# A change to a kernel

A Trainium2 kernel in Tile. Each change is traced through the code before it is run; then its result is given, and at the end why.

## The inputs

From the reference program:

~~~python
D_MODEL = 1024
BATCH = 1
SEQ = 256
DEPTH = 2
HEAD_DIM = 64
GRID_W = 64
Q_BLOCK = 128
EPS = 1e-6
NEG_BIG = -1e30
F_MIN = 1e-6
A_HEADS = 6
A_KV_HEADS = 2
ROPE_THETA = 10000.0
B_HEADS = 4
B_KEY_DIM = 64
B_CHUNK = 64
C_HEADS = 6
C_KV_HEADS = 2
C_BRANCHES = ((128, 1), (512, 4), (2048, 16))
D_FF = 2816
CONV_W = 3
A_W = A_HEADS * HEAD_DIM
B_W = B_HEADS * HEAD_DIM
B_K = B_HEADS * B_KEY_DIM
C_W = C_HEADS * HEAD_DIM
MIX_W = A_W + B_W + C_W
SPLITS = (A_W, A_KV_HEADS * HEAD_DIM, A_KV_HEADS * HEAD_DIM,
          B_K, B_K, B_K, B_W, B_W,
          C_W, C_KV_HEADS * HEAD_DIM, C_KV_HEADS * HEAD_DIM)
IN_W = sum(SPLITS)
CONV_CH = 512
CONV_K = 3
FOX_HEADS = 8
FOX_WIDTH = FOX_HEADS * HEAD_DIM
EVEN_IN = 3 * CONV_CH + 3 * FOX_WIDTH + FOX_HEADS
NSA_GROUPS = 4
NSA_HPG = 4
NSA_HEADS = NSA_GROUPS * NSA_HPG
NSA_WIDTH = NSA_HEADS * HEAD_DIM
NSA_KV = NSA_GROUPS * HEAD_DIM
CMP_LEN = 32
CMP_STRIDE = 16
SLC_LEN = 64
SLC_TOPN = 16
WINDOW = 512
SLC_QCHUNK = 16
def setup_inputs(seed=0):
    out = dict(first_inputs(seed))
    for name, value in second_inputs(seed + 1).items():
        if name != "x":
            out[name + "_2"] = value
    return out
def setup_inputs(seed=0):
    import zlib
    import numpy as np
    out = dict(_drawn_inputs(seed))
    spreads = {}
    factors = {'norm_g': 4.089,
     'a_q_norm': 8.0,
     'a_k_norm': 8.0,
     'b_out_norm': 8.0,
     'c_q_norm': 8.0,
     'c_k_norm': 8.0,
     'conv_b': 5.767,
     'ada_b_2': 5.015,
     'norm_g_2': 2.739,
     'even_q_g_2': 56.248,
     'even_k_g_2': 56.525,
     'odd_b_gate_2': 64.0,
     'odd_q_g_2': 47.817,
     'odd_k_g_2': 43.206,
     'odd_cmp_pos_2': 50.295,
     'rel_table_2': 26.28,
     'even_b_f_2': 30.912,
     'odd_cmp_w1_2': 3.312,
     'odd_cmp_w2_2': 2.738,
     'peer_w_q_2': 3.102,
     'peer_keys_2': 3.149,
     'peer_u_2': 3.807,
     'peer_v_2': 3.122}
    for name, (base, spread) in spreads.items():
        noise = np.random.default_rng([zlib.crc32(name.encode()), seed]).standard_normal(out[name].shape)
        drawn = base * np.exp(spread * noise) if base else spread * noise
        out[name] = jnp.asarray(drawn.astype(out[name].dtype))
    for name, factor in factors.items():
        out[name] = (out[name] * factor).astype(out[name].dtype)
    return out
~~~

## The kernel

This version passes the check below. Parts that the changes do not touch are left out, as marked.

~~~python
from contextlib import ExitStack
import math
import numpy as np
import concourse.bass as bass
import concourse.tile as tile
from concourse import mybir
from concourse.masks import make_identity
F32 = mybir.dt.float32
F32R = mybir.dt.float32r
BF16 = mybir.dt.bfloat16
I32 = mybir.dt.int32
U32 = mybir.dt.uint32
U8 = mybir.dt.uint8
AF = mybir.ActivationFunctionType
OP = mybir.AluOpType
AX = mybir.AxisListType
PSUM = bass.MemoryType.PSUM
S = 256
D = 1024
NCH = 8
EPS = 1e-6
NEG = -1e30
NFF = 22
NE = 128
NH = 112
J_TOP = 72
J_W0 = 38
# ... lines 28 to 33 stand in the diff
    return np.ascontiguousarray(
        w.reshape(K // 128, 128, N // 128, 128).transpose(2, 1, 0, 3)
    ).reshape(N // 128, 128, (K // 128) * 128)
def _rows(w, per):
    K, N = w.shape
    return np.ascontiguousarray(
        w.reshape(K // 128 // per, per, 128, N).transpose(0, 2, 1, 3)
    ).reshape(K // 128 // per, 128, per * N)
def _cols(v):
    return v.reshape(-1, 128).T
def _hd(w, o, h):
    return w[:, o + 64 * h : o + 64 * h + 64]
def _dup(g):
    return np.concatenate([g, g])[:, None]
def _pad(v):
    out = np.zeros((128, 1), np.float32)
    out[: v.shape[0], 0] = v
    return out
def _first_w_in(w):
    parts = []
    for h in range(4):
        parts += [_hd(w, 896, h), _hd(w, 1152, h)]
    parts += [w[:, 640:896], w[:, 1664:1920]]
    for c in range(3):
        parts += [_hd(w, 0, c), _hd(w, 0, 3 + c)]
    parts += [w[:, 384:512]]
    for c in range(3):
        parts += [_hd(w, 1920, c), _hd(w, 1920, 3 + c)]
    parts += [w[:, 2304:2432]]
    v = np.concatenate([w[:, 512:640], w[:, 1408:1664], w[:, 2432:2560]], axis=1)
    return _blocks(np.concatenate(parts, axis=1)), _rows(v, 2)
def _first_w_out(w):
# ... lines 66 to 69 left out
    parts.append(w[384:640])
# ... lines 71 to 76 left out
def _even_w_in(w):
    parts = [w[:, 1536:2048], w[:, 2048:2560]]
    for j in range(4):
        for o in (512, 1024, 0):
            parts.append(w[:, o + j * 128 : o + j * 128 + 128])
# ... lines 82 to 87 left out
def _odd_w_in(w):
    parts = [w[:, 1024:1280], w[:, 1280:1536], w[:, 1536:1792], w[:, 2048:2304]]
    for h in _NSA_HEADS:
        parts.append(_hd(w, 0, h))
# ... lines 92 to 99 left out
def _vectors(i):
    cols = []
    at = [0]
    def put(name, a):
        a = np.ascontiguousarray(a, dtype=np.float32)
        assert a.shape[0] == 128
        VEC[name] = (at[0], a.shape[1])
        at[0] += a.shape[1]
        cols.append(a)
# ... lines 109 to 121 left out
    VEC["split"] = (at[0], 0)
    for l in range(2):
# ... lines 124 to 126 left out
        if l == 0:
            VEC["split"] = (VEC["split"][0], at[0])
# ... lines 129 to 140 left out
def _constants():
    c = {}
    sel = np.zeros((128, 12, 32), np.float32)
    for ch in range(12):
        sel[:64, ch, 2 * ch] = 1
        sel[64:, ch, 2 * ch + 1] = 1
    c["c_sel"] = sel.reshape(128, 384)
    c["c_selT"] = np.ascontiguousarray(sel.transpose(2, 1, 0)).reshape(32, 1536)
# ... lines 149 to 172 left out
    for lv in range(7):
        m = 1 << lv
        same = (a[:, None] // (2 * m)) == (a[None, :] // (2 * m))
        masks.append(same & ((a[:, None] // m) != (a[None, :] // m)))
# ... lines 177 to 185 left out
    oh = np.zeros((33, 384), np.float32)
    for k in range(384):
        if dist[k] >= 0:
            oh[bucket[k], k] = 1
        else:
            oh[32, k] = NEG
    c["c_rel"] = oh
# ... lines 193 to 199 left out
def _arrays(i):
# ... lines 201 to 204 left out
    for l in range(2):
        a[f"ada{l}"] = _ada(i["w_ada"][l])
        a[f"win{l}"], a[f"wv{l}"] = _first_w_in(i["w_in"][l])
        a[f"wout{l}"] = _first_w_out(i["w_out"][l])
        a[f"wup{l}"] = _ffn_up(i["w_up"][l])
        a[f"wdn{l}"] = _blocks(i["w_down"][l])
        a[f"ada{2 + l}"] = _ada(i["ada_w_2"][l])
        a[f"pwq{l}"] = _blocks(i["peer_w_q_2"][l])
        keys = i["peer_keys_2"][l]
        kt = np.zeros((128, 256), np.float32)
        kt[:64, :128] = keys[0].T
        kt[64:, 128:] = keys[1].T
        a[f"pk{l}"] = kt
        u = i["peer_u_2"][l].reshape(128, 128, 8, 128)
        a[f"pu{l}"] = np.ascontiguousarray(u.transpose(1, 3, 2, 0)).reshape(128, 128, 1024)
        a[f"pv{l}"] = np.ascontiguousarray(i["peer_v_2"][l].reshape(128, 128, 1024).transpose(1, 0, 2))
    a["ewin"], a["ewv"], a["ewf"] = _even_w_in(i["even_w_in_2"][0])
    a["ewout"] = _blocks(i["even_w_out_2"][0])
    a["owin"], a["owv"], a["owg"] = _odd_w_in(i["odd_w_in_2"][0])
    a["owout"] = _odd_w_out(i["odd_w_out_2"][0])
    w1 = i["odd_cmp_w1_2"][0].reshape(2, 16, 128, 64)
    a["ocw1"] = np.ascontiguousarray(w1.transpose(2, 0, 1, 3)).reshape(128, 2048)
    a["ocw2"] = np.ascontiguousarray(i["odd_cmp_w2_2"][0].transpose(1, 0, 2)).reshape(64, 128)
    a["rel"] = i["rel_table_2"]
    a["vecs"] = _vectors(i)
    a.update(_constants())
    return {k: np.ascontiguousarray(v) for k, v in a.items()}
class Prog:
    def __init__(self, tc, A, out, first=0, last=8):
        self.tc, self.nc, self.A, self.out = tc, tc.nc, A, out
        self.first, self.last = first, last
# ... lines 236 to 241 stand in the diff
        kw = {}
        if space is not None:
            kw["space"] = space
        if side is not None:
            kw["side"] = side
        return self.tc.tile_pool(name=name, bufs=bufs, reuse_waits="tile", **kw)
    def vec(self, name, k=None):
# ... lines 249 to 259 stand in the diff
        if (l // 2, self.wn) not in self.csil:
            t = self.csp.tile([128, 1024], F32, name="csil", tag="csil", bufs=1)
            nc.sync.dma_start(t, self.A[f"c{l // 2 + 1}"].to_broadcast([128, 1024]))
            nc.scalar.activation(t, t, AF.Silu)
            self.csil[l // 2, self.wn] = t
        if o == 0:
            self.mods[l] = self.cp.tile([128, 48], F32, name=f"mod{l}")
        raw = self.load(self.A[f"ada{l}"][o], [128, 1024])
        nc.vector.tensor_tensor_reduce(
            out=raw, in0=raw, in1=self.csil[l // 2, self.wn], scale=1.0, scalar=0.0,
            op0=OP.mult, op1=OP.add, accum_out=self.mods[l][:, o : o + 1])
    def need(self, l, k):
        while self.ada and self.ada[0] < (l, 8 * k + 8):
            self.ada_step()
    def split(self, raw, shape, tag="w"):
        nc = self.nc
        hi = self.wp.tile(shape, F32R, name="whi", tag="whi", bufs=self.wbufs[1])
        lo = self.wp.tile(shape, F32R, name="wlo", tag="wlo", bufs=self.wbufs[1])
        nc.scalar.copy(hi, raw)
        nc.vector.tensor_sub(lo, raw, hi)
        return hi, lo
    def weights(self, es, raw, parts):
        self.wn += 1
        self.wbufs = (raw, parts)
        self.wp = self.csp = es.enter_context(self.pool(name=f"wts{self.wn}", bufs=2))
    def load(self, src, shape):
        raw = self.wp.tile(shape, F32, name="raw", tag="raw", bufs=self.wbufs[0])
        self.nc.sync.dma_start(raw, src)
        return raw
    def psum(self, es, mm, att=0):
        self.pn = getattr(self, "pn", 0) + 1
        self.mm = es.enter_context(self.pool(name=f"mm{self.pn}", bufs=mm, space=PSUM))
        if att:
            self.at = es.enter_context(self.pool(name=f"at{self.pn}", bufs=att, space=PSUM))
    def bank(self):
        return self.mm.tile([128, 512], F32, name="mm", tag="mm")
    def bank2(self):
        return self.bank().rearrange("p (a b)->p a b", a=2)
    def behind(self, ins, prev):
        if prev is not None:
            self.tc.add_manual_dep(ins.ins, prev.ins.name,
                                   mybir.DependencyInfo(mybir.DependencyClass.NoSync, mybir.DependencyReason.DATA),
                                   reason="groups of one bank")
    def mm3(self, ps, w, x, start, stop):
        nc = self.nc
        (wh, wl), (xh, xl) = w, x
        a = nc.tensor.matmul(ps, wh, xh, start=start, stop=False)
        nc.tensor.matmul(ps, wh, xl, start=False, stop=False)
        return a, nc.tensor.matmul(ps, wl, xh, start=False, stop=stop)
    def gemm(self, w, blocks, x, consume, kc=8, early=False):
        blocks = list(blocks)
        if early and self.pre is not None:
            n = min(EARLY, len(blocks))
            self.gemm_early(w, blocks[:n], consume)
            blocks = blocks[n:]
        for b in blocks:
            p = self.bank()[:, 0:S]
            self.gemm_block(p, w, b, x, kc)
            consume(b, p)
    def gemm_block(self, p, w, b, x, kc):
        k = 0
        while k < kc:
            kn = min(8, kc - k)
            raw = self.load(w[b][:, k * 128 : (k + kn) * 128].rearrange("p (k n)->p k n", n=128), [128, kn, 128])
            wh, wl = self.split(raw, [128, kn, 128])
            for q in range(kn):
# ... lines 326 to 332 stand in the diff
        for b in blocks:
            p = self.bank()
            self.gemm_block(p[:, 0 : S + 2], w, b, xa, 8)
            t = self.sq.tile([128, S + 2], F32, name="ev", tag="ev", bufs=2)
            nc.vector.tensor_mul(t[:, 0:S], p[:, 0:S], y)
            nc.scalar.copy(t[:, S : S + 2], p[:, S : S + 2])
            nc.scalar.activation(t[:, 0:S], t[:, 0:S], AF.Identity, bias=t[:, S : S + 1])
            consume(b, t[:, 0:S])
    def gemm_v(self, w, hi, lo, V):
        nc = self.nc
        ps = [self.bank() for _ in range(2)]
        for i in range(4):
            raw = self.load(w[i].rearrange("p (k n)->p k n", n=512), [128, 2, 512])
            wh, wl = self.split(raw, [128, 2, 512])
            for q in range(2):
                k = 2 * i + q
# ... lines 349 to 355 stand in the diff
        self.mm3(ps, w, x, start, stop)
    def rsqrt(self, pool, src, P, N, inv_n, tag):
        nc = self.nc
        t = pool.tile([128, 3, N], F32, name=tag, tag=tag)
        v, y, u = (t[:P, k, :] for k in range(3))
        nc.scalar.activation(y, src, AF.Abs_reciprocal_sqrt, bias=self.eps[:P, 0:1], scale=inv_n)
        nc.vector.tensor_scalar(out=v, in0=src, scalar1=inv_n, scalar2=EPS, op0=OP.mult, op1=OP.add)
        nc.vector.scalar_tensor_tensor(out=u, in0=y, scalar=-0.5, in1=y, op0=OP.mult, op1=OP.mult)
        nc.vector.tensor_mul(u, u, v)
        nc.vector.scalar_tensor_tensor(out=y, in0=u, scalar=1.5, in1=y, op0=OP.add, op1=OP.mult)
        return y
    def open_scratch(self):
        self.ns = ExitStack()
        self.nn = getattr(self, "nn", 0) + 1
        self.sq = self.ns.enter_context(self.pool(name=f"np{self.nn}", bufs=1, side="right"))
        self.pairs[1] = tuple(self.sq.tile([128, NCH, S + 2], F32R, name=f"pair1{c}") for c in "hl")
    def close_scratch(self):
        self.ns.close()
    def open_x(self, es, src):
        self.xn = getattr(self, "xn", 0) + 1
        xp = es.enter_context(self.pool(name=f"x{self.xn}", bufs=1, side="right"))
        self.X = xp.tile([128, NCH, S], F32, name="X")
        self.nc.scalar.dma_start(self.X, src.rearrange("p (c t)->p c t", c=NCH))
    def mod_part(self, l, k):
        nc = self.nc
        self.need(l, k)
        t = self.cp.tile([128, 8], F32, name=f"mp{l}{k}")
        nc.vector.tensor_add(t, self.mods[l][:, 8 * k : 8 * k + 8], self.vec(f"ada_b{l}")[:, 8 * k : 8 * k + 8])
        if k in (1, 4):
            nc.vector.scalar_tensor_tensor(out=t, in0=t, scalar=1.0, in1=self.vec(f"ng{l}{k // 4}"),
                                           op0=OP.add, op1=OP.mult)
# ... lines 387 to 390 left out
    def prepare(self, l, which):
# ... lines 392 to 398 left out
        ps = self.ssp.tile([128, 512], F32, name="ss", tag="ss")
        self.ahead = (a, b, ps[:, 0:S], (hi, lo))
    def square(self, c):
        nc = self.nc
        sq = self.sq.tile([128, S], F32, name="sq", tag="sq", bufs=2)
        nc.scalar.activation(sq, self.X[:, c, :], AF.Square)
        nc.tensor.matmul(self.ahead[2], self.ones, sq, start=(c == 0), stop=(c == NCH - 1))
    def norm(self, l, which):
        nc = self.nc
        first = self.ahead is None
        if first:
            a = self.mod_part(l, 1 + 3 * which)
            b = self.mod_part(l, 0 + 3 * which)
            ps = self.ssp.tile([128, 512], F32, name="ss", tag="ss")
# ... lines 413 to 415 left out
        a, b, ss, xa = self.ahead
        self.ahead = None
        y = self.rsqrt(self.sq, ss, 128, S, 1.0 / D, "rs")
        hi, lo = self.h = self.pair(1 - which)
        for c in range(NCH):
            t = self.sq.tile([128, S], F32, name="sq", tag="sq", bufs=2)
# ... lines 422 to 427 left out
    def residual(self, gate, nxt=None):
        nc = self.nc
        if nxt is not None:
            self.prepare(*nxt)
        def consume(b, p):
            x = self.X[:, b, :]
            nc.vector.scalar_tensor_tensor(out=x, in0=p, scalar=gate[:, b : b + 1], in1=x, op0=OP.mult, op1=OP.add)
            if nxt is not None:
# ... lines 436 to 440 left out
        return consume
    def selectors(self, pool, n, nh):
        self.sel = pool.tile([128, n, nh], F32, name="sel")
        self.selT = pool.tile([nh, n, 128], F32, name="selT")
        self.nc.scalar.dma_start(self.sel, self.A["c_sel"].rearrange("p (a b)->p a b", b=32)[:, 0:n, 0:nh])
        self.nc.scalar.dma_start(self.selT, self.A["c_selT"].rearrange("p (a b)->p a b", b=128)[0:nh, 0:n, :])
    def head_ss(self, nh):
        ps = self.ssp.tile([128, 512], F32, name="ss", tag="ss")
        return ps[:nh, 0:S]
    def head_bc(self, rstd, nh, c):
        ps = self.mi.tile([128, 512], F32, name="mi", tag="mi")
        self.nc.tensor.matmul(ps[:, 0:S], self.selT[:nh, c, :], rstd, start=True, stop=True)
        return ps[:, 0:S]
    def probs_T(self, pool, P0, P1, causal):
        nc = self.nc
        pt = self.mi.tile([128, 2, S], F32, name="mi", tag="mi")
        T = pool.tile([128, 2, S], F32, name="PT", tag="PT", bufs=2)
        nc.tensor.transpose(pt[:, 0, 0:128], P0[:, 0:128], self.ident)
        nc.tensor.transpose(pt[:, 0, 128:256], P1[:, 0:128], self.ident)
        if not causal:
            nc.tensor.transpose(pt[:, 1, 0:128], P0[:, 128:256], self.ident)
        nc.tensor.transpose(pt[:, 1, 128:256], P1[:, 128:256], self.ident)
        if causal:
            nc.scalar.copy(T.rearrange("p a b->p (a b)")[:, 0:256], pt.rearrange("p a b->p (a b)")[:, 0:256])
            nc.scalar.copy(T[:, 1, 128:256], pt[:, 1, 128:256])
        else:
            nc.scalar.copy(T, pt)
        return T
    def split_o(self, p, hi, lo, c):
        nc = self.nc
        nc.scalar.copy(hi[:, c, :], p)
        nc.vector.tensor_sub(lo[:, c, :], p, hi[:, c, :])
    def mixers(self, l):
        tc, nc, A = self.tc, self.nc, self.A
        self.norm(l, 0)
# ... lines 476 to 482 stand in the diff
            nc.scalar.dma_start(rope, A["c_rope"].rearrange("p (a b)->p a b", a=2))
            nc.scalar.dma_start(dil, A["c_dil"].rearrange("p (a b)->p a b", a=6))
            levf = wk.tile([128, 8, 128], F32, name="Kt", tag="Kt")
            nc.scalar.dma_start(levf, A["c_lev"].rearrange("p (a b)->p a b", a=8))
            nc.gpsimd.tensor_copy(lev, levf)
            f = big.tile([128, 4, S], F32, name="f")
            q = big.tile([128, 4, S], F32, name="q")
# ... lines 490 to 496 stand in the diff
                if b < 4:
                    nc.scalar.activation(f[:, b, :], p, AF.Sigmoid)
                elif b < 6:
                    for e in range(2):
                        h = 2 * (b - 4) + e
                        src = p[64 * e : 64 * e + 64, :]
                        nc.scalar.copy(q[0:64, h, :], src)
                        nc.vector.tensor_copy(q[64:128, h, :], src)
                elif b < 8:
                    nc.scalar.activation(g[:, b - 6, :], p, AF.Silu)
                else:
                    c = b - 8
                    s = (self.vec(f"aqg{l}") if c < 3 else self.vec(f"akg{l}") if c == 3 else
                         cg if c < 7 else self.vec(f"ckg{l}"))
# ... lines 511 to 538 stand in the diff
                        kT = qg[off : off + 64, q0 + 3, :]
                        sp = self.at.tile([128, 2, S], F32, name="s", tag="s")
                        Pm = wk.tile([128, 2, S], F32, name="P", tag="P")
                        st = wk.tile([128, 8], F32, name="st", tag="st")
                        for qb in range(2):
                            nc.tensor.matmul(sp[:, qb, :], qT[:, qb * 128 : qb * 128 + 128], kT, start=True, stop=True)
                        if mixer == 0:
                            nc.vector.tensor_reduce(out=st[:, 0:2], in_=sp, op=OP.max, axis=AX.X)
                            nc.vector.tensor_scalar(out=st[:, 2:4], in0=st[:, 0:2], scalar1=-0.125, scalar2=None, op0=OP.mult)
                            for qb in range(2):
                                nc.scalar.activation(Pm[:, qb, :], sp[:, qb, :], AF.Exp, bias=st[:, 2 + qb : 3 + qb],
                                                     scale=0.125, accum_out=st[:, 4 + qb : 5 + qb])
                        else:
                            for qb in range(2):
                                nc.vector.tensor_tensor_reduce(
                                    out=Pm[:, qb, :], in0=sp[:, qb, :], in1=dil[:, h, 128 - 128 * qb : 384 - 128 * qb],
                                    scale=1.0, scalar=NEG, op0=OP.add, op1=OP.max, accum_out=st[:, qb : qb + 1])
                            nc.vector.tensor_scalar(out=st[:, 2:4], in0=st[:, 0:2], scalar1=-1.0, scalar2=None, op0=OP.mult)
                            for qb in range(2):
                                nc.scalar.activation(Pm[:, qb, :], Pm[:, qb, :], AF.Exp, bias=st[:, 2 + qb : 3 + qb],
                                                     accum_out=st[:, 4 + qb : 5 + qb])
                        nc.vector.reciprocal(st[:, 6:8], st[:, 4:6])
                        for qb in range(2):
                            nc.vector.tensor_scalar(out=Pm[:, qb, :], in0=Pm[:, qb, :], scalar1=st[:, 6 + qb : 7 + qb],
                                                    scalar2=None, op0=OP.mult)
                        T = self.probs_T(wk, Pm[:, 0, :], Pm[:, 1, :], False)
                        for kb in range(2):
# ... lines 566 to 571 stand in the diff
        nc = self.nc
        lb, oml = self.lower[l]
        if l > 0:
            for h in range(4):
                nc.vector.tensor_scalar(out=f[:, h, :], in0=f[:, h, :], scalar1=oml[:, h : h + 1],
                                        scalar2=lb[:, h : h + 1], op0=OP.mult, op1=OP.add)
        nc.vector.tensor_scalar(out=f, in0=f, scalar1=1e-6, scalar2=None, op0=OP.max)
        lo_, up = slice(0, 64), slice(64, 128)
        pre = big.tile([128, 4, S], F32, name="pre")
        suf = big.tile([128, 4, S], F32, name="suf")
        tots = [big.tile([128, 1024], F32, name="tot0"), big.tile([128, 512], F32, name="tot1")]
        kg = wk.tile([128, 4, S], F32, name="Kt", tag="Kt")
        flat = lambda a: a.rearrange("p h t->p (h t)")
        nc.scalar.activation(tots[0], flat(f), AF.Ln)
        nc.vector.tensor_scalar(out=f, in0=f, scalar1=-1.0, scalar2=1.0, op0=OP.mult, op1=OP.add)
        nc.vector.tensor_scalar(out=kg, in0=f, scalar1=1.2e-38, scalar2=None, op0=OP.max)
        nc.scalar.activation(pre[up], kg[up], AF.Ln)
        nc.scalar.activation(suf[lo_], kg[lo_], AF.Ln)
        nc.scalar.copy(flat(pre)[lo_], tots[0][lo_])
        nc.scalar.copy(flat(suf)[up], tots[0][up])
        at = big.tile([128, 2, 4, S], F32, name="attn")
        nc.gpsimd.memset(at, 0.0)
        Qs = [big.tile([128, 4, S], F32, name=f"Qt{i}") for i in range(2)]
        for t in Qs:
            nc.gpsimd.memset(t, 0.0)
        def score(Kt, Qt, lv):
            for sb in range(2):
                t = slice(sb * 128, sb * 128 + 128)
                ps = self.mi.tile([128, 4, 128], F32, name="mi", tag="mi")
                for h in range(4):
                    nc.tensor.matmul(ps[:, h, :], Kt[:, h, t], Qt[:, h, t], start=True, stop=True)
# ... lines 603 to 608 stand in the diff
            tot = tots[lv % 2][:, 0 : 2 * nb].rearrange("p (b two)->p b two", two=2)
            G = wk.tile([128, nb, m], F32, name="G", tag="G")
            Qt = Qs[lv % 2]
            Kt = wk.tile([128, 4, S], F32, name="Kt", tag="Kt")
            nc.gpsimd.memset(half(Kt, 1)[lo_], 0.0)
            nc.gpsimd.memset(half(Kt, 0)[up], 0.0)
            nc.scalar.activation(G[lo_], half(pre, 1)[lo_], AF.Exp)
            nc.scalar.activation(G[up], half(suf, 0)[up], AF.Exp)
            nc.scalar.activation(half(Kt, 0)[lo_], half(suf, 0)[lo_], AF.Exp)
            nc.scalar.activation(half(Kt, 1)[up], half(pre, 1)[up], AF.Exp)
            nc.vector.tensor_mul(half(Qt, 1)[lo_], half(q, 1)[lo_], G[lo_])
            nc.vector.tensor_mul(half(Qt, 0)[up], half(q, 0)[up], G[up])
            if lv < 7:
                nc.vector.tensor_add(half(pre, 1), half(pre, 1), tot[:, :, 0:1].to_broadcast([128, nb, m]))
                nc.vector.tensor_add(half(suf, 0), half(suf, 0), tot[:, :, 1:2].to_broadcast([128, nb, m]))
                nc.vector.tensor_add(tots[(lv + 1) % 2][:, 0:nb].unsqueeze(2), tot[:, :, 0:1], tot[:, :, 1:2])
                score(Kt, Qt, lv + 1)
            else:
                for sb, r in ((0, lo_), (1, up)):
                    ts = slice(sb * 128, sb * 128 + 128)
                    tt = slice(128 - sb * 128, 256 - sb * 128)
                    ps = self.mi.tile([128, 4, 128], F32, name="mi", tag="mi")
# ... lines 631 to 640 stand in the diff
                    nc.tensor.matmul(o[64 * e : 64 * e + 64, :], V[:, sb, 128 + 64 * h : 192 + 64 * h], at[:, sb, h, :],
# ... lines 642 to 653 stand in the diff
    def ffn(self, l):
        tc, nc, A = self.tc, self.nc, self.A
        self.norm(l, 1)
        with ExitStack() as es:
            big = es.enter_context(self.pool(name=f"ffn{l}", bufs=1))
            wk = es.enter_context(self.pool(name=f"fwk{l}", bufs=2))
            ah = big.tile([128, NFF, S], F32R, name="ah")
            al = big.tile([128, NFF, S], F32R, name="al")
            cw = [self.vec(f"cw{l}{k}") for k in range(3)]
            cb = self.vec(f"cb{l}")
            ys = {}
            def consume(b, p):
                j, e = b // 2, b % 2
                k = j + NFF * e
                y = wk.tile([128, S], F32, name="y", tag=f"y{e}")
                nc.scalar.activation(y, p, AF.Identity, scale=cw[1][:, k : k + 1], bias=cb[:, k : k + 1])
                nc.vector.scalar_tensor_tensor(out=y[:, 1:S], in0=p[:, 0 : S - 1], scalar=cw[0][:, k : k + 1],
                                               in1=y[:, 1:S], op0=OP.mult, op1=OP.add)
                nc.vector.scalar_tensor_tensor(out=y[:, 0 : S - 1], in0=p[:, 1:S], scalar=cw[2][:, k : k + 1],
                                               in1=y[:, 0 : S - 1], op0=OP.mult, op1=OP.add)
                ys[e] = y
                if e == 1:
                    a = ys[0]
                    nc.scalar.activation(a, a, AF.Silu)
                    nc.vector.tensor_mul(y, y, a)
                    nc.scalar.copy(ah[:, j, :], y)
                    nc.vector.tensor_sub(al[:, j, :], y, ah[:, j, :])
            self.gemm(A[f"wup{l}"], range(2 * NFF), self.h, consume, early=True)
            gate = self.mod_part(l, 5)
            self.gemm(A[f"wdn{l}"], range(8), (ah, al), self.residual(gate, (l + 1, 0) if l + 1 < self.last / 2 else None), kc=NFF)
    def even(self):
        tc, nc, A = self.tc, self.nc, self.A
        l = 2
        self.norm(l, 0)
        with ExitStack() as es:
            big = es.enter_context(self.pool(name="ev", bufs=1))
            wk = es.enter_context(self.pool(name="evw", bufs=2))
            self.selectors(big, 12, 24)
# ... lines 692 to 695 left out
            qg = big.tile([128, 8, S], F32, name="qg")
            V = big.tile([128, 2, 512], F32, name="V")
            oh, ol = self.pair(0)
            qs = big.tile([128, 1], F32, name="qs")
            nc.vector.tensor_scalar(out=qs, in0=self.vec("eqg"), scalar1=0.125, scalar2=None, op0=OP.mult)
            ss = self.head_ss(16)
            cu = {}
            def consume(b, p):
                if b < 8:
                    sq = wk.tile([128, S], F32, name="hsq", tag="hsq")
                    nc.scalar.activation(sq, p, AF.Square)
                    nc.scalar.activation(qg[:, b, :], p, AF.Copy, scale=(qs if b < 4 else self.vec("ekg")))
                    nc.tensor.matmul(ss, self.sel[:, b, 0:16], sq, start=(b == 0), stop=(b == 7))
# ... lines 709 to 724 left out
                else:
                    y = cu[1]
                    nc.vector.tensor_mul(y, y, p)
                    nc.scalar.copy(oh[:, j, :], y)
                    nc.vector.tensor_sub(ol[:, j, :], y, oh[:, j, :])
            self.gemm(A["ewin"], range(8), self.h, consume, early=True)
            self.forget_gates(big, L2, R2)
            self.gemm_v(A["ewv"], *self.h, V)
            self.gemm(A["ewin"], range(8, 20), self.h, consume)
            rstd = self.rsqrt(big, ss, 16, S, 1.0 / 64, "rsh")
            for c in range(8):
                bc = self.head_bc(rstd, 16, c)
                nc.vector.tensor_mul(qg[:, c, :], qg[:, c, :], bc)
            for c in range(4):
                o = self.at.tile([128, S], F32, name="o", tag="o")
                for hf in range(2):
                    off = 64 * hf
                    h = 2 * c + hf
                    qT = qg[off : off + 64, c, :]
                    kT = qg[off : off + 64, 4 + c, :]
                    sp = self.at.tile([128, 2, S], F32, name="s", tag="s")
# ... lines 746 to 769 left out
                    nc.tensor.matmul(o[off : off + 64, :], V[:, 0, 64 * h : 64 * h + 64], T[:, 0, :], start=True, stop=False)
                    nc.tensor.matmul(o[off : off + 64, 128:256], V[:, 1, 64 * h : 64 * h + 64], T[:, 1, 128:256],
                                     start=False, stop=True)
                self.split_o(o, oh, ol, 4 + c)
            gate = self.mod_part(l, 2)
            self.gemm(A["ewout"], range(8), (oh, ol), self.residual(gate, (l, 1) if self.last > 5 else None))
    def forget_gates(self, big, L2, R2):
        nc, A = self.nc, self.A
# ... lines 778 to 811 left out
    def odd(self):
        tc, nc, A = self.tc, self.nc, self.A
        l = 3
        self.norm(l, 0)
        with ExitStack() as es:
            big = es.enter_context(self.pool(name="od", bufs=1))
            wk = es.enter_context(self.pool(name="odw", bufs=2))
            self.selectors(big, 12, 24)
# ... lines 820 to 825 left out
            ps = self.mi.tile([128, 512], F32, name="mi", tag="mi")
# ... lines 827 to 830 left out
            with self.pool(name="odfl", bufs=1) as fp:
                flip = fp.tile([128, 128], F32, name="flip")
                nc.scalar.dma_start(flip, A["c_flip"])
                for k in range(8):
# ... lines 835 to 837 left out
                    ps = self.mi.tile([128, 512], F32, name="mi", tag="mi")
# ... lines 839 to 850 left out
            qg = big.tile([128, 8, S], F32, name="qg")
            V = big.tile([128, 2, 512], F32, name="V")
            oh, ol = self.pair(0)
            qs = big.tile([128, 1], F32, name="qs")
            nc.vector.tensor_scalar(out=qs, in0=self.vec("oqg"), scalar1=0.125, scalar2=None, op0=OP.mult)
            ss = self.head_ss(24)
            dst = [(ks, 0, "okg1"), (ks, 1, "okg1"), (kw, 0, "okg2"), (kw, 1, "okg2")]
            def consume(b, p):
# ... lines 859 to 867 left out
                sq = wk.tile([128, S], F32, name="hsq", tag="hsq")
                nc.scalar.activation(sq, p, AF.Square)
# ... lines 870 to 872 left out
                else:
                    nc.scalar.activation(qg[:, n - 4, :], p, AF.Copy, scale=qs)
                nc.tensor.matmul(ss, self.sel[:, n, 0:24], sq, start=(n == 0), stop=(n == 11))
            self.gemm(A["owin"], range(16), self.h, consume, early=True)
# ... lines 877 to 888 left out
            ps = self.mi.tile([128, 512], F32, name="mi", tag="mi")
# ... lines 890 to 893 left out
            self.gemm_v(A["owv"], *self.h, V)
            vcx = big.tile([128, 4, 4, 64], F32, name="vcx")
            nc.gpsimd.memset(vcx, 0.0)
            for kv in range(2):
                ps = self.mi.tile([128, 512], F32, name="mi", tag="mi")
                hp = ps[0:64, 0:60]
                for c in range(16):
                    bl = wk.tile([128, 4, 15], F32, name="bl", tag="bl")
                    src = kk[kv][:, :, bass.DynSlice(2 * c, 15, step=16)]
# ... lines 903 to 908 left out
                if kv == 0:
                    p2 = self.mi.tile([128, 512], F32, name="mi", tag="mi")
# ... lines 911 to 915 left out
                    p3 = self.mi.tile([128, 512], F32, name="mi", tag="mi")
                    nc.tensor.matmul(p3[0:64, 0:64], self.ones[0:64, 0:64], sqp, start=True, stop=True)
                    rc = self.rsqrt(wk, p3[0:64, 0:64], 64, 64, 1.0 / 64, "rsc")
# ... lines 919 to 921 left out
                else:
                    for gi in range(4):
                        p2 = self.mi.tile([128, 512], F32, name="mi", tag="mi")
# ... lines 925 to 927 left out
            rstd = self.rsqrt(big, ss, 24, S, 1.0 / 64, "rsh")
            for n in range(12):
                bc = self.head_bc(rstd, 24, n)
                t = dst[n][0][:, dst[n][1], :] if n < 4 else qg[:, n - 4, :]
                nc.vector.tensor_mul(t, t, bc)
            ncm = (7, 15)
            for c8 in range(8):
                o = self.at.tile([128, S], F32, name="o", tag="o")
                for hf in range(2):
# ... lines 937 to 942 left out
                    qT = qg[r, c8, :]
# ... lines 944 to 948 left out
                    for qb in range(2):
# ... lines 950 to 952 left out
                        sa = self.at.tile([128, 2, S], F32, name="s", tag="s").rearrange("p a b->p (a b)")
                        nc.tensor.matmul(sa[:, 0:n], qT[:, t], ks[r, gc, 0:n], start=True, stop=True)
                        nc.tensor.matmul(sa[:, 256 : 256 + n], qT[:, t], kw[r, gc, 0:n], start=True, stop=True)
                        sc = self.mi.tile([128, 512], F32, name="mi", tag="mi")
                        nc.tensor.matmul(sc[:, 0:16], qT[:, t], kcn[r, gc, :], start=True, stop=True)
                        bias = strip[:, h, S - n :]
                        cb = strip[:, h, bass.DynSlice(159 - 128 * qb, nn, step=16)]
# ... lines 960 to 985 left out
                    pt = self.mi.tile([128, 2, S], F32, name="mi", tag="mi")
# ... lines 987 to 991 left out
                    for i, T in ((0, Ts), (1, Tw)):
                        vo = 256 * i + 64 * gi
                        nc.tensor.matmul(o[r, :], V[:, 0, vo : vo + 64], T[:, 0, :], start=False, stop=False)
                        nc.tensor.matmul(o[r, 128:256], V[:, 1, vo : vo + 64], T[:, 1, 128:256], start=False, stop=(i == 1))
                self.split_o(o, oh, ol, c8)
            gate = self.mod_part(l, 2)
            self.gemm(A["owout"], range(8), (oh, ol), self.residual(gate, (l, 1) if self.last > 7 else None))
    def peer(self, i):
        tc, nc, A = self.tc, self.nc, self.A
        l = 2 + i
        self.norm(l, 1)
        with ExitStack() as es:
            tail = es.enter_context(self.pool(name=f"pt{i}", bufs=1)).tile([128, NE - NH, S], F32, name="tail")
            q = tail[:, 0:8, :]
            def consume(b, p):
                nc.scalar.copy(q[:, b, :], p)
            self.gemm(A[f"pwq{i}"], range(8), self.h, consume, early=True)
# ... lines 1009 to 1013 left out
            wk = es2.enter_context(self.pool(name=f"pw{i}", bufs=1, side="right"))
# ... lines 1015 to 1018 left out
            def pieces(j0, j1):
                out = []
                if j0 < min(j1, NH):
                    out.append((H[:, j0 : min(j1, NH), :], j0, min(j1, NH)))
                if max(j0, NH) < j1:
                    out.append((tail[:, max(j0, NH) - NH : j1 - NH, :], max(j0, NH), j1))
# ... lines 1025 to 1030 left out
            def scatter(t0, n):
                ps = self.mi.tile([128, 4, 128], F32, name="mi", tag="mi")
# ... lines 1033 to 1049 left out
            for j in range(NE):
# ... lines 1051 to 1060 left out
                while tasks and spent < n_top * (j + 1) / J_TOP:
                    cost, task = tasks.pop(0)
# ... lines 1063 to 1072 left out
                while T < min(ready, S * (j - J_W0) / (NE - 2.0 - J_W0)):
                    scatter(T, j + 1 if j % 2 == 1 else j)
                    T += 4
            while T < S:
# ... lines 1077 to 1079 left out
            with ExitStack() as es3:
# ... lines 1081 to 1083 left out
                self.pace = 0.5
                acc = [self.bank2() for _ in range(4)]
                for j in range(NE):
# ... lines 1087 to 1099 left out
                    self.background()
                gate = self.mod_part(l, 5)
                self.sq = wk
# ... lines 1103 to 1105 left out
    def topk_tasks(self, i, big, wk, q, keys, ijg):
# ... lines 1107 to 1116 left out
        def heads(tb, h):
            def f():
                ps = self.mi.tile([128, 512], F32, name="mi", tag="mi")
# ... lines 1120 to 1155 left out
        def finish(tb):
# ... lines 1157 to 1162 left out
            ps = self.mi.tile([128, 512], F32, name="mi", tag="mi")
# ... lines 1164 to 1169 left out
        for tb in range(2):
            out += [(4.2, heads(tb, h)) for h in range(8)]
            out.append((1.0, lambda tb=tb: index(tb)))
            out += [(2.0, lambda p=p, hh=hh: lookup(p, hh)) for p in range(2) for hh in range(4)]
            out.append((0.8, lambda tb=tb: finish(tb)))
# ... lines 1175 to 1196 left out
    def build(self):
        tc, nc, A = self.tc, self.nc, self.A
        with ExitStack() as es:
            self.cp = es.enter_context(self.pool(name="const", bufs=1))
            self.mi = es.enter_context(self.pool(name="mi", bufs=2, space=PSUM))
            self.ssp = es.enter_context(self.pool(name="ss", bufs=1, space=PSUM))
# ... lines 1203 to 1225 left out
            for st in range(self.first, self.last):
                if vs is None or st == 4:
                    if vs is not None:
# ... lines 1229 to 1237 left out
                with ExitStack() as ws:
                    self.weights(ws, *WBUFS[st])
                    self.psum(ws, *BANKS[st])
                    self.pace = PACE[st]
# ... lines 1242 to 1254 left out
    A = {}
# ... lines 1256 to 1258 left out
        A[name] = nc.dram_tensor(n, a.shape, mybir.dt.from_np(a.dtype), kind="ExternalInput").ap()
# ... lines 1260 to 1266 left out
~~~

## The check

Each version is built for the chip and then run in the instruction-level simulator with its race detector on. The run must end, and the outputs must be finite and agree with the reference within bounds. A version can fail by a data race, a semaphore race, a deadlock, NaN or inf, wrong values, a read of memory that it has not written, or a refusal by the build. The simulator fills memory that was never written with NaN and refuses most reads of bytes that still belong to an earlier tile. Tile gives a tile its slot at its first write; tiles of one tag take their slots in the order in which the code first writes them, while other ready work may be reordered; a deadlock over slots is found when the kernel is built.

## Change 1, to the kernel above

~~~diff
--- before.py
+++ after.py
@@ -28,6 +28,7 @@
 EARLY = 4
 BANKS = [(3, 1), (5, 0)] * 2 + [(3, 1), (5, 0)] * 2
 WBUFS = [(5, 4), (8, 6), (5, 4), (8, 6), (5, 4), (4, 3), (5, 4), (4, 3)]
+DRAIN = [1.0, 1.0]
 PACE = [1.2, 0.55, 1.2, 0.55, 1.0, 0.0, 0.0, 0.0]
 def _blocks(w):
     K, N = w.shape
@@ -236,6 +237,7 @@
         self.wn = 0
         self.ada = []
         self.due, self.pace = 0.0, 0.0
+        self.side, self.turn, self.spin = [], 0.0, 0.0
         self.pre = None
         self.ahead = None
     def pool(self, name, bufs, space=None, side=None):
@@ -249,11 +251,33 @@
         o, n = VEC[name]
         o -= self.vec0
         return self.vecs[:, o : o + n] if k is None else self.vecs[:, o + k : o + k + 1]
-    def background(self):
-        self.due += self.pace
+    def background(self, pace=None):
+        self.due += self.pace if pace is None else pace
         while self.due >= 1.0 and self.ada:
             self.due -= 1.0
             self.ada_step()
+    def between(self):
+        self.background()
+        self.turn += self.spin
+        while self.turn >= 1.0 and self.side:
+            self.turn -= 1.0
+            self.step()
+    def beside(self, gens, spin):
+        self.side += gens
+        self.turn, self.spin = 0.0, spin
+    def step(self):
+        g = self.side[0]
+        try:
+            next(g)
+        except StopIteration:
+            self.side.pop(0)
+    def drain(self, pace=0.0):
+        while self.side:
+            n = len(self.side)
+            self.step()
+            self.background(pace)
+            if len(self.side) == n:
+                self.side.append(self.side.pop(0))
     def ada_step(self):
         nc = self.nc
         l, o = self.ada.pop(0)
@@ -326,7 +350,7 @@
                 self.mm3(p, (wh[:, q, :], wl[:, q, :]), (x[0][:, k + q, :], x[1][:, k + q, :]),
                          k + q == 0, k + q == kc - 1)
             k += kn
-            self.background()
+            self.between()
     def gemm_early(self, w, blocks, consume):
         nc = self.nc
         xa, y = self.pre
@@ -349,7 +373,7 @@
                 for tb in range(2):
                     t = slice(tb * 128, tb * 128 + 128)
                     self.mm3r(ps[tb], (hi[:, k, t], lo[:, k, t]), (wh[:, q, :], wl[:, q, :]), k == 0, k == 7)
-            self.background()
+            self.between()
         for tb in range(2):
             nc.scalar.copy(V[:, tb, :], ps[tb])
     def mm3r(self, ps, w, x, start, stop):
@@ -476,7 +500,7 @@
         with ExitStack() as es:
             big = es.enter_context(self.pool(name=f"mix{l}", bufs=1))
             wk = es.enter_context(self.pool(name=f"mwk{l}", bufs=2))
-            self.selectors(big, 8, 16)
+            self.selectors(big, 4, 8)
             rope = big.tile([128, 2, S], F32, name="rope")
             dil = big.tile([128, 6, 384], F32, name="dil")
             lev = big.tile([128, 8, 128], U8, name="lev")
@@ -490,7 +514,7 @@
             g = big.tile([128, 2, S], F32, name="g")
             qg = big.tile([128, 8, S], F32, name="qg")
             V = big.tile([128, 2, 512], F32, name="V")
-            ss = self.head_ss(16)
+            ss = {}
             cg = big.tile([128, 1], F32, name="cg")
             nc.vector.tensor_scalar(out=cg, in0=self.vec(f"cqg{l}"), scalar1=0.125, scalar2=None, op0=OP.mult)
             def consume(b, p):
@@ -511,28 +535,31 @@
                     sq = wk.tile([128, S], F32, name="hsq", tag="hsq")
                     nc.scalar.activation(sq, p, AF.Square)
                     nc.scalar.activation(qg[:, c, :], p, AF.Copy, scale=s)
-                    nc.tensor.matmul(ss, self.sel[:, c, 0:16], sq, start=(c == 0), stop=(c == 7))
-            self.gemm(A[f"win{l}"], range(16), self.h, consume, early=True)
-            self.gemm_v(A[f"wv{l}"], *self.h, V)
+                    if c % 4 == 0:
+                        ss[c // 4] = self.head_ss(8)
+                    nc.tensor.matmul(ss[c // 4], self.sel[:, c % 4, :], sq, start=(c % 4 == 0), stop=(c % 4 == 3))
             oh, ol = self.pair(0)
-            rstd = self.rsqrt(wk, ss, 16, S, 1.0 / 64, "Kt")
-            swap = list(range(16, 32)) + list(range(16))
-            for c in range(8):
-                bc = self.head_bc(rstd, 16, c)
-                if c < 4:
-                    sh = wk.tile([128, S], F32, name="rsh", tag="rsh")
-                    nc.vector.stream_shuffle(sh, qg[:, c, :], swap)
-                    nc.gpsimd.tensor_mul(sh, sh, rope[:, 1, :])
-                    nc.vector.tensor_mul(qg[:, c, :], qg[:, c, :], rope[:, 0, :])
-                    nc.vector.tensor_add(qg[:, c, :], qg[:, c, :], sh)
-                nc.vector.tensor_mul(qg[:, c, :], qg[:, c, :], bc)
-            self.hgrn(l, big, wk, f, q, g, V, lev, oh, ol)
-            for mixer in range(2):
+            def attend(mixer):
                 q0 = 4 * mixer
                 vo = 384 * mixer
+                rstd = self.rsqrt(wk, ss[mixer], 8, S, 1.0 / 64, "Kt")
+                swap = list(range(16, 32)) + list(range(16))
+                for n in (3, 0, 1, 2):
+                    c = q0 + n
+                    bc = self.head_bc(rstd, 8, n)
+                    if mixer == 0:
+                        sh = wk.tile([128, S], F32, name="rsh", tag="rsh")
+                        nc.vector.stream_shuffle(sh, qg[:, c, :], swap)
+                        nc.gpsimd.tensor_mul(sh, sh, rope[:, 1, :])
+                        nc.vector.tensor_mul(qg[:, c, :], qg[:, c, :], rope[:, 0, :])
+                        nc.vector.tensor_add(qg[:, c, :], qg[:, c, :], sh)
+                    nc.vector.tensor_mul(qg[:, c, :], qg[:, c, :], bc)
+                    if n == 0:
+                        yield
                 for c in range(3):
                     o = self.at.tile([128, S], F32, name="o", tag="o")
                     for hf in range(2):
+                        yield
                         off = 64 * hf
                         h = 3 * hf + c
                         qT = qg[off : off + 64, q0 + c, :]
@@ -566,6 +593,15 @@
                             nc.tensor.matmul(o[off : off + 64, :], V[:, kb, vo + off : vo + off + 64], T[:, kb, :],
                                              start=(kb == 0), stop=(kb == 1))
                     self.split_o(o, oh, ol, 3 * mixer + c)
+            w = A[f"win{l}"]
+            self.gemm(w, range(8, 12), self.h, consume, early=True)
+            self.gemm_v(A[f"wv{l}"], *self.h, V)
+            self.beside([attend(0)], 0.8)
+            self.gemm(w, range(0, 8), self.h, consume)
+            self.beside([self.hgrn(l, big, wk, f, q, g, V, lev, oh, ol)], 1.0)
+            self.gemm(w, range(12, 16), self.h, consume)
+            self.beside([attend(1)], 0.0)
+            self.drain(DRAIN[l])
             gate = self.mod_part(l, 2)
             self.gemm(A[f"wout{l}"], range(8), (oh, ol), self.residual(gate, (l, 1) if self.last > 2 * l + 1 else None))
     def hgrn(self, l, big, wk, f, q, g, V, lev, oh, ol):
@@ -603,6 +639,7 @@
                 nc.vector.copy_predicated(at[:, sb, :, t], lev[:, lv : lv + 1, :].to_broadcast([128, 4, 128]), ps)
         score(f, q, 0)
         for lv in range(8):
+            yield
             m = 1 << lv
             nb = 1024 // (2 * m)
             half = lambda a, e: flat(a).rearrange("p (b two m)->p b two m", two=2, m=m)[:, :, e, :]
@@ -631,10 +668,11 @@
                     for h in range(4):
                         nc.tensor.matmul(ps[:, h, :], Kt[r, h, ts], Qt[r, h, tt], start=True, stop=True)
                     nc.scalar.copy(at[:, sb, :, tt], ps)
-        ss = self.head_ss(4)
+        yield
+        ss = self.head_ss(8)
         oc = wk.tile([128, 2, S], F32, name="oc", tag="oc", bufs=1)
         for c in range(2):
-            o = self.at.tile([128, S], F32, name="o", tag="o")
+            o = self.mi.tile([128, 512], F32, name="mi", tag="mi")[:, 0:S]
             for e in range(2):
                 h = 2 * c + e
                 for sb in range(2):
@@ -642,12 +680,12 @@
                                      start=(sb == 0), stop=(sb == 1))
             sq = wk.tile([128, S], F32, name="hsq", tag="hsq")
             nc.scalar.activation(sq, o, AF.Square)
-            nc.tensor.matmul(ss, self.sel[:, c, 0:4], sq, start=(c == 0), stop=(c == 1))
+            nc.tensor.matmul(ss, self.sel[:, c, :], sq, start=(c == 0), stop=(c == 1))
             nc.vector.scalar_tensor_tensor(out=oc[:, c, :], in0=o, scalar=self.vec(f"bog{l}"), in1=g[:, c, :],
                                            op0=OP.mult, op1=OP.mult)
-        rstd = self.rsqrt(wk, ss, 4, S, 1.0 / 64, "Kt")
+        rstd = self.rsqrt(wk, ss, 8, S, 1.0 / 64, "Kt")
         for c in range(2):
-            bc = self.head_bc(rstd, 4, c)
+            bc = self.head_bc(rstd, 8, c)
             nc.vector.tensor_mul(oc[:, c, :], oc[:, c, :], bc)
             nc.scalar.copy(oh[:, 6 + c, :], oc[:, c, :])
             nc.vector.tensor_sub(ol[:, 6 + c, :], oc[:, c, :], oh[:, 6 + c, :])
~~~

### Trace

1. Hunks, in the diff's order.
- `DRAIN = [1.0, 1.0]`: a constant, indexed by `l`.
- `__init__`: `side`, `turn`, `spin`.
- `background(pace=None)`, `between`, `beside`, `step`, `drain`: a trace-time scheduler of Python generators.
- `gemm_block`, `gemm_v`: `between()` in place of `background()`.
- `mixers`: `selectors(big, 4, 8)`; `ss` becomes a dict of two `head_ss(8)` tiles (PSUM tag `ss`, one slot); rotary, norm and attention move into generator `attend`; the gemm is cut into blocks 8-11, 0-7 and 12-15.
- `hgrn`: a generator with a yield per level and one before the output; its `o` moves from `at` to tag `mi`; `ss` gets 8 rows.

2. Schedule of steps by hand. `gemm_block` with `kc=8` calls `between` once per block, before `consume`. Blocks 8-11 and the four `gemm_v` trips run with `side` empty. `beside([attend(0)], 0.8)` then sees eight trips with `turn` 0.8, 1.6, 1.4, 1.2, about 1.0, and so on. Trips 2, 3, 4, 5, 7, 8 step; if rounding leaves trip 5 below 1.0, trip 6 steps instead, six either way. `attend` yields once after n=0 and six times in the head loop, so it needs 8 steps. The next `beside` leaves `side=[attend(0), hgrn]`. Since `step` does not rotate, the four trips of blocks 12-15 run attend steps 7 and 8 (the eighth pops it), then hgrn steps 1 and 2. `drain` starts with `[hgrn, attend(1)]` and alternates h3, a1, h4, a2, ..., h9, a7, h10 (popped), a8.

3. Can the single `ss` slot deadlock? Code order of its tiles up to h10: the norm's `ss`, read by `rsqrt` before the first gemm; `ss[0]`, written at blocks 8-11; `ss[1]`, first written at block 12; the hgrn tile, first written in h10. `ss[0]` is last read by `rsqrt` in a1 of `attend(0)`, at trip 2 of blocks 0-7, before block 12. `ss[1]` is read by `attend(1)`'s `rsqrt` at a1, thirteen drain iterations before h10. Each holder's last reader therefore precedes the next first write in code. Had hgrn finished before a1, there would be a cycle through `ss` and `Kt`; the rotation in `drain` excludes it.

4. Is an accumulation group in that bank cut by another start? `ss[1]` stays open over blocks 12-15, across a7, a8, h1, h2. Those write `at` tiles and `mi` tiles, in other banks. The PSUM page of the Trainium skill says a first matmul clears bits over its own bank and written quadrants only. No other tile lives in the `ss` bank, so the sum survives.

5. Selector shapes. `sel[:64, ch, 2 * ch] = 1` puts channels 0-3 in columns 0-7, so `0:n, 0:nh` = `0:4, 0:8` holds every needed one. `selT` is `[8, 4, 128]`, loaded from rows 0-7. `head_bc(rstd, 8, n)` uses n = 0..3, matching `c % 4`. In hgrn only c = 0, 1 accumulate; rows 4-7 are written with exact zeros because all eight columns of `sel[:, c, :]` enter. `rsqrt` there gives about 1/sqrt(1e-6) = 1000, finite, and `selT` multiplies it by 0. Nothing unwritten is read.

6. Data order. `attend(0)` needs `qg` 0-3 (blocks 8-11) and `V` columns 0-127: both precede it. `hgrn` needs `f`, `q`, `g` from blocks 0-7: its generator is only added after that gemm, and calling it runs no body. `attend(1)` needs `qg` 4-7, finished before `drain`. In `attend`, order 3, 0, yield, 1, 2 completes in step 2; the first score matmul is in step 3. `swap`, `rope` and the factor `bc` commute as in the old order.

7. Slots held across yields. Tag `Kt` has two slots. In the drain: h3's Kt, then `rstd` at a1, then h4's Kt, then `rstd`'s last use in a2, then h5's Kt. h4 takes h3's slot, whose `score` matmuls precede; h5 takes whichever slot is free, h4's, whose `score` matmuls precede, or `rstd`'s, last read in a2. No later reader blocks an earlier writer. For `attend(0)`, its `rstd` is finished before hgrn's first Kt. `o` of tag `o` is held across yields, but `attend(0)` is exhausted before `attend(1)` exists, and hgrn no longer uses that tag.

8. Tag `mi`, two slots: `head_bc`, `pt`, `score`'s `ps`, hgrn's own `ps` at level 7 and the new `o` each live inside one step; `bc` is consumed before `yield`. In h10 the two `o` tiles take the two slots, each freed by Square and `scalar_tensor_tensor` before the `head_bc` calls. The `[:, 0:S]` view is legal PSUM: 1 KiB of one bank, groups per 64-partition half. That closes the suspicion.

9. Does writing `oh` during blocks 0-7 destroy the gemm's input? `self.h = self.pair(1 - which)` with which = 0 is pair 1; `oh, ol = self.pair(0)`. The early gemm's `xa` is set in left-out lines, but its reads all come in the first gemm, before any `oh` write, and Tile orders a write after tracked reads. Chunks 0-2, 3-5 and 6-7 are all written before `wout`.

10. Early path. `gemm_early` now evacuates blocks 8-11; `EARLY` = 4 equals the block count, so the remainder is empty. `consume` gets an SBUF `t`: Square, Copy and the matmul on `sq` accept it. Blocks 0-3 now come straight from PSUM to ScalarE, which may read it.

11. `ada` pacing. `drain(1.0)` adds 16 steps per mixer, so layer 2's modulation may begin a stage earlier. `csil` has one slot, and entries pop in order, so the older tile has no reader after the newer. `mods` tiles are distinct names in `cp`. The list's construction is left out, but only pop time moves.

12. SBUF. `sel` and `selT` shrink; no tag grows. After the mixer `side` is empty and `spin` is 0.0, so later gemms act as before.

13. Weighing: the riskiest new access is hgrn's `ss` taking the sole slot while `ss[1]` may be unread. It is closed by `self.side.append(self.side.pop(0))`, which puts a1 ahead of h10. The remaining doubt lies in the left-out `pair` and `norm` lines. The forecast is a pass.

Verdict before the run: it passes the check (chance of passing: 88 in 100).

### Result

The version passed the check.

## Why change 1 passed

A near version deadlocked:

~~~text
DeadlockException: Deadlock detected!
Tile mm_1683 (needed by I-1690, InstMatmult from kernel.py::326) is waiting for a slot of tag 'mm' (without tag= or offset=, a tile's tag is its name) of pool 'mm1' (bufs=3); all of that tag's slots are held by mm_1560, mm_1603, mm_1643.
Tile whi_1726 (needed by I-1728, InstTensorCopy from kernel.py::298) is waiting for a slot of tag 'whi' (without tag= or offset=, a tile's tag is its name) of pool 'wts1' (bufs=4); all of that tag's slots are held by whi_1563, whi_1606, whi_1646, whi_1686.
[cut]
~~~

From that version to this one:

~~~diff
--- before.py
+++ after.py
@@ -29,4 +29,5 @@
 BANKS = [(3, 1), (5, 0)] * 2 + [(3, 1), (5, 0)] * 2
 WBUFS = [(5, 4), (8, 6), (5, 4), (8, 6), (5, 4), (4, 3), (5, 4), (4, 3)]
+DRAIN = [1.0, 1.0]
 PACE = [1.2, 0.55, 1.2, 0.55, 1.0, 0.0, 0.0, 0.0]
 def _blocks(w):
@@ -251,9 +252,11 @@
         o -= self.vec0
         return self.vecs[:, o : o + n] if k is None else self.vecs[:, o + k : o + k + 1]
-    def background(self):
-        self.due += self.pace
+    def background(self, pace=None):
+        self.due += self.pace if pace is None else pace
         while self.due >= 1.0 and self.ada:
             self.due -= 1.0
             self.ada_step()
+    def between(self):
+        self.background()
         self.turn += self.spin
         while self.turn >= 1.0 and self.side:
@@ -269,8 +272,9 @@
         except StopIteration:
             self.side.pop(0)
-    def drain(self):
+    def drain(self, pace=0.0):
         while self.side:
             n = len(self.side)
             self.step()
+            self.background(pace)
             if len(self.side) == n:
                 self.side.append(self.side.pop(0))
@@ -347,5 +351,5 @@
                          k + q == 0, k + q == kc - 1)
             k += kn
-            self.background()
+            self.between()
     def gemm_early(self, w, blocks, consume):
         nc = self.nc
@@ -370,5 +374,5 @@
                     t = slice(tb * 128, tb * 128 + 128)
                     self.mm3r(ps[tb], (hi[:, k, t], lo[:, k, t]), (wh[:, q, :], wl[:, q, :]), k == 0, k == 7)
-            self.background()
+            self.between()
         for tb in range(2):
             nc.scalar.copy(V[:, tb, :], ps[tb])
@@ -598,5 +602,5 @@
             self.gemm(w, range(12, 16), self.h, consume)
             self.beside([attend(1)], 0.0)
-            self.drain()
+            self.drain(DRAIN[l])
             gate = self.mod_part(l, 2)
             self.gemm(A[f"wout{l}"], range(8), (oh, ol), self.residual(gate, (l, 1) if self.last > 2 * l + 1 else None))
@@ -669,5 +673,5 @@
         oc = wk.tile([128, 2, S], F32, name="oc", tag="oc", bufs=1)
         for c in range(2):
-            o = self.at.tile([128, S], F32, name="o", tag="o")
+            o = self.mi.tile([128, 512], F32, name="mi", tag="mi")[:, 0:S]
             for e in range(2):
                 h = 2 * c + e
~~~

The easiest place to break is hgrn's last step, where `o` is now `self.mi.tile([128, 512], F32, name="mi", tag="mi")[:, 0:S]`. In the near version that line read `self.at.tile([128, S], F32, name="o", tag="o")`, and `BANKS[0] = (3, 1)` gives the `at` pool one buffer per tag.

`drain` alternates to h9, a7, h10, a8. Step a7 writes the first half of attend(1)'s third `o`; the second half and `split_o` come in a8. An hgrn `o` on that tag cannot get the slot before a8 ends. In turn, a8's `probs_T` needs a `mi` tile first written after h10's `head_bc` tiles, and those depend through `rstd` and `ss` on hgrn's `o`. That is a cycle. On tag `mi`, both hgrn tiles are filled and read inside one step, so it is gone.

The rule, from the statement of the check, is that tiles of one tag are first written in code order. The printed message names only `mm` and `whi`. Nearly evenly spaced ids there (43, 40 and 40 apart) suggest consecutive blocks, likely the `wout` gemm, starved of `oh`, `ol`. The `o` wait itself is likely in the cut part. The other edits move modulation work or rename the stepping, and do not alter that order.

On a chip. No chip run of this version is shown, and a pass in the simulator leaves that open.

The trace in hindsight. Step 7 decided it, with "hgrn no longer uses that tag", and step 8 showed the `mi` tiles freed within h10. Step 13 ranked the `ss` slot as riskiest; the near version points to `o` instead.

Step 4 is false in "across a7, a8, h1, h2". `gemm_block` calls `between` before `consume`, so a7 runs before block 12's first `ss[1]` matmul. The sum is open across a8, h1 and h2 only. The conclusion stands.

Recounted and right: eight attend steps, ten hgrn steps, sixteen drain iterations, and thirteen from a1 to h10. Step 9 (`pair`, `pre`) and step 11 (the `ada` list) rested partly on left-out lines. The pass settles those doubts for the simulator check.

To carry over. When generators are interleaved at trace time, list every one-slot PSUM tile held across a `yield`. Check that no other generator first writes the same tag before the holder's last reader, following the cycle through other shared tags.
